# Hand-over between attention/mLSTM, FFN-up and FFN-down: per-tag PSUM pools, ordered SP loads, staged residual reload, later squares and spills

A Trainium2 kernel in Tile, reviewed for correctness before it was run.

## The reference

~~~python
import jax, jax.numpy as jnp
from jax import lax
import numpy as np
D_MODEL = 1024
BATCH = 1
SEQ = 1024
DEPTH = 2
N_MIXERS = 2
N_MLSTM_LAYERS = (DEPTH + N_MIXERS - 1) // N_MIXERS
N_ATTN_LAYERS = DEPTH // N_MIXERS
MLSTM_HEADS = 4
MLSTM_QK_DIM = D_MODEL // (2 * MLSTM_HEADS)
MLSTM_V_DIM = D_MODEL // MLSTM_HEADS
MLSTM_CHUNK = 128
MLSTM_N_GATES = 4 * MLSTM_HEADS
MLSTM_IN_WIDTH = 2 * MLSTM_HEADS * MLSTM_QK_DIM + 2 * D_MODEL + MLSTM_N_GATES
FGATE_BIAS_LO = 3.0
FGATE_BIAS_HI = 6.0
ATTN_HEAD_DIM = 64
ATTN_Q_HEADS = D_MODEL // ATTN_HEAD_DIM
ATTN_KV_HEADS = 4
ATTN_GROUP = ATTN_Q_HEADS // ATTN_KV_HEADS
WINDOW = 128
ATTN_BLOCK = 128
ATTN_IN_WIDTH = (ATTN_Q_HEADS + 2 * ATTN_KV_HEADS) * ATTN_HEAD_DIM
ROPE_THETA = 10000.0
D_FF = -(-(8 * D_MODEL) // (3 * 256)) * 256
EPS = 1e-6
kernel_name = "bidir_mlstm_swa_hybrid_trunk"
def rmsnorm(x, w):
    xf = x.astype(jnp.float32)
    y = xf * lax.rsqrt(jnp.mean(xf * xf, axis=-1, keepdims=True) + EPS)
    return (y * w.astype(jnp.float32)).astype(x.dtype)
def rope(x, positions):
    half = x.shape[-1] // 2
    inv_freq = ROPE_THETA ** (-jnp.arange(half, dtype=jnp.float32) / half)
    ang = positions.astype(jnp.float32)[..., None] * inv_freq
    cos = jnp.cos(ang)[:, :, None, :]
    sin = jnp.sin(ang)[:, :, None, :]
    xf = x.astype(jnp.float32)
    x1, x2 = xf[..., :half], xf[..., half:]
    return jnp.concatenate([x1 * cos - x2 * sin, x2 * cos + x1 * sin], axis=-1)
def mlstm_chunkwise(q, k, v, log_i, log_f):
    B, H, S, dk = q.shape
    dv = v.shape[-1]
    L = MLSTM_CHUNK
    NC = S // L
    q = q.reshape(B, H, NC, L, dk)
    k = k.reshape(B, H, NC, L, dk)
    v = v.reshape(B, H, NC, L, dv)
    log_i = log_i.reshape(B, H, NC, L)
    b = jnp.cumsum(log_f.reshape(B, H, NC, L), axis=-1)
    b_last = b[..., -1]
    a = b_last[..., None] - b + log_i
    a_max = jnp.max(a, axis=-1)
    w = jnp.exp(a - a_max[..., None])
    kv_chunk = jnp.einsum('bhcl,bhcld,bhcle->bhcde', w, k, v)
    k_chunk = jnp.einsum('bhcl,bhcld->bhcd', w, k)
    def step(carry, xs):
        C, n, m = carry
        kv_c, k_c, bl_c, am_c = xs
        m_new = jnp.maximum(bl_c + m, am_c)
        s_prev = jnp.exp(bl_c + m - m_new)
        s_cur = jnp.exp(am_c - m_new)
        C_new = s_prev[..., None, None] * C + s_cur[..., None, None] * kv_c
        n_new = s_prev[..., None] * n + s_cur[..., None] * k_c
        return (C_new, n_new, m_new), (C, n, m)
    init = (jnp.zeros((B, H, dk, dv), jnp.float32),
            jnp.zeros((B, H, dk), jnp.float32),
            jnp.zeros((B, H), jnp.float32))
    xs = (jnp.moveaxis(kv_chunk, 2, 0), jnp.moveaxis(k_chunk, 2, 0),
          jnp.moveaxis(b_last, 2, 0), jnp.moveaxis(a_max, 2, 0))
    _, (C_prev, n_prev, m_prev) = lax.scan(step, init, xs)
    C_prev = jnp.moveaxis(C_prev, 0, 2)
    n_prev = jnp.moveaxis(n_prev, 0, 2)
    m_prev = jnp.moveaxis(m_prev, 0, 2)
    tril = jnp.tril(jnp.ones((L, L), dtype=bool))
    D = b[..., :, None] - b[..., None, :] + log_i[..., None, :]
    D = jnp.where(tril, D, -jnp.inf)
    g = b + m_prev[..., None]
    m_t = jnp.maximum(g, jnp.max(D, axis=-1))
    s = jnp.einsum('bhcld,bhcsd->bhcls', q, k) * jnp.exp(D - m_t[..., None])
    inter = jnp.exp(g - m_t)
    num = (jnp.einsum('bhcls,bhcse->bhcle', s, v)
           + inter[..., None] * jnp.einsum('bhcld,bhcde->bhcle', q, C_prev))
    den = jnp.sum(s, axis=-1) + inter * jnp.einsum('bhcld,bhcd->bhcl', q, n_prev)
    den = jnp.maximum(jnp.abs(den), jnp.exp(-m_t))
    return (num / den[..., None]).reshape(B, H, S, dv)
def mlstm_mixer(h, w_in, b_gate, norm_w, w_out):
    B, S, _ = h.shape
    H, dk, dv = MLSTM_HEADS, MLSTM_QK_DIM, MLSTM_V_DIM
    proj = h @ w_in
    o1 = H * dk
    o2 = 2 * H * dk
    o3 = o2 + D_MODEL
    o4 = o3 + D_MODEL
    q = proj[..., :o1].reshape(B, S, H, dk).transpose(0, 2, 1, 3).astype(jnp.float32) * (dk ** -0.5)
    k = proj[..., o1:o2].reshape(B, S, H, dk).transpose(0, 2, 1, 3).astype(jnp.float32)
    v = proj[..., o2:o3].reshape(B, S, H, dv).transpose(0, 2, 1, 3).astype(jnp.float32)
    o_gate = jax.nn.sigmoid(proj[..., o3:o4].astype(jnp.float32))
    gates = (proj[..., o4:] + b_gate).astype(jnp.float32)
    gates = gates.reshape(B, S, 4, H).transpose(2, 0, 3, 1)
    i_fwd, f_fwd, i_bwd, f_bwd = gates[0], gates[1], gates[2], gates[3]
    h_fwd = mlstm_chunkwise(q, k, v, i_fwd, jax.nn.log_sigmoid(f_fwd))
    flip = lambda t: t[:, :, ::-1]
    h_bwd = flip(mlstm_chunkwise(flip(q), flip(k), flip(v), flip(i_bwd),
                                 flip(jax.nn.log_sigmoid(f_bwd))))
    hs = h_fwd + h_bwd
    hs = hs * lax.rsqrt(jnp.mean(hs * hs, axis=-1, keepdims=True) + EPS)
    hs = hs.transpose(0, 2, 1, 3).reshape(B, S, H * dv) * norm_w.astype(jnp.float32)
    return (hs * o_gate).astype(h.dtype) @ w_out
def window_attn_mixer(h, positions, w_in, sink, w_out):
    B, S, _ = h.shape
    Hq, Hkv, G, hd, L = ATTN_Q_HEADS, ATTN_KV_HEADS, ATTN_GROUP, ATTN_HEAD_DIM, ATTN_BLOCK
    NB = S // L
    proj = h @ w_in
    q = proj[..., :Hq * hd].reshape(B, S, Hq, hd)
    k = proj[..., Hq * hd:(Hq + Hkv) * hd].reshape(B, S, Hkv, hd)
    v = proj[..., (Hq + Hkv) * hd:].reshape(B, S, Hkv, hd)
    q = rope(q, positions).reshape(B, NB, L, Hkv, G, hd)
    k = rope(k, positions)
    def band(t):
        tp = jnp.pad(t, ((0, 0), (L, L), (0, 0), (0, 0))).reshape(B, NB + 2, L, Hkv, hd)
        return jnp.concatenate([tp[:, :-2], tp[:, 1:-1], tp[:, 2:]], axis=2)
    k_band = band(k)
    v_band = band(v).astype(jnp.float32)
    scores = jnp.einsum('bcqhgd,bckhd->bchgqk', q, k_band) * (hd ** -0.5)
    qi = jnp.arange(L)
    kj = jnp.arange(3 * L)
    in_window = jnp.abs(kj[None, :] - L - qi[:, None]) <= WINDOW
    k_pos = jnp.arange(NB)[:, None] * L - L + kj[None, :]
    k_valid = (k_pos >= 0) & (k_pos < S)
    mask = in_window[None, :, :] & k_valid[:, None, :]
    scores = jnp.where(mask[None, :, None, None], scores, -jnp.inf)
    sink_l = sink.astype(jnp.float32).reshape(Hkv, G)[None, None, :, :, None]
    m = jnp.maximum(jnp.max(scores, axis=-1), sink_l)
    p = jnp.exp(scores - m[..., None])
    denom = jnp.sum(p, axis=-1) + jnp.exp(sink_l - m)
    out = jnp.einsum('bchgqk,bckhd->bcqhgd', p, v_band)
    out = out / denom.transpose(0, 1, 4, 2, 3)[..., None]
    return out.reshape(B, S, Hq * hd).astype(h.dtype) @ w_out
def swiglu(h, w_in, w_out):
    gu = h @ w_in
    gate, up = gu[..., :D_FF], gu[..., D_FF:]
    return (jax.nn.silu(gate) * up) @ w_out
def setup_inputs(seed: int = 0) -> dict:
    key = jax.random.key(seed)
    ks = jax.random.split(key, 16)
    f32 = jnp.float32
    def w(k, shape, fan_in):
        return jax.random.normal(k, shape, f32) * (fan_in ** -0.5)
    x = jax.random.normal(ks[0], (BATCH, SEQ, D_MODEL), f32)
    positions = jnp.broadcast_to(jnp.arange(SEQ, dtype=jnp.int32), (BATCH, SEQ))
    norm_mix_w = 1.0 + 0.02 * jax.random.normal(ks[1], (DEPTH, D_MODEL), f32)
    norm_ffn_w = 1.0 + 0.02 * jax.random.normal(ks[2], (DEPTH, D_MODEL), f32)
    norm_final_w = 1.0 + 0.02 * jax.random.normal(ks[3], (D_MODEL,), f32)
    mlstm_w_in = w(ks[4], (N_MLSTM_LAYERS, D_MODEL, MLSTM_IN_WIDTH), D_MODEL)
    fbias = jnp.linspace(FGATE_BIAS_LO, FGATE_BIAS_HI, MLSTM_HEADS, dtype=f32)
    base = jnp.stack([jnp.zeros_like(fbias), fbias, jnp.zeros_like(fbias), fbias], axis=0)
    mlstm_b_gate = (base[None] + 0.1 * jax.random.normal(ks[5], (N_MLSTM_LAYERS, 4, MLSTM_HEADS), f32)
                    ).reshape(N_MLSTM_LAYERS, MLSTM_N_GATES)
    mlstm_norm_w = 1.0 + 0.02 * jax.random.normal(ks[6], (N_MLSTM_LAYERS, D_MODEL), f32)
    mlstm_w_out = w(ks[7], (N_MLSTM_LAYERS, D_MODEL, D_MODEL), D_MODEL)
    attn_w_in = w(ks[8], (N_ATTN_LAYERS, D_MODEL, ATTN_IN_WIDTH), D_MODEL)
    attn_sink = 0.5 * jax.random.normal(ks[9], (N_ATTN_LAYERS, ATTN_Q_HEADS), f32)
    attn_w_out = w(ks[10], (N_ATTN_LAYERS, ATTN_Q_HEADS * ATTN_HEAD_DIM, D_MODEL), ATTN_Q_HEADS * ATTN_HEAD_DIM)
    ffn_w_in = w(ks[11], (DEPTH, D_MODEL, 2 * D_FF), D_MODEL)
    ffn_w_out = w(ks[12], (DEPTH, D_FF, D_MODEL), D_FF)
    return {"x": x, "positions": positions, "norm_mix_w": norm_mix_w, "norm_ffn_w": norm_ffn_w,
            "norm_final_w": norm_final_w, "mlstm_w_in": mlstm_w_in, "mlstm_b_gate": mlstm_b_gate,
            "mlstm_norm_w": mlstm_norm_w, "mlstm_w_out": mlstm_w_out, "attn_w_in": attn_w_in,
            "attn_sink": attn_sink, "attn_w_out": attn_w_out, "ffn_w_in": ffn_w_in,
            "ffn_w_out": ffn_w_out}
def reference(x, positions, norm_mix_w, norm_ffn_w, norm_final_w, mlstm_w_in, mlstm_b_gate,
              mlstm_norm_w, mlstm_w_out, attn_w_in, attn_sink, attn_w_out, ffn_w_in, ffn_w_out):
    for i in range(DEPTH):
        j = i // N_MIXERS
        hn = rmsnorm(x, norm_mix_w[i])
        if i % N_MIXERS == 0:
            x = x + mlstm_mixer(hn, mlstm_w_in[j], mlstm_b_gate[j], mlstm_norm_w[j], mlstm_w_out[j])
        else:
            x = x + window_attn_mixer(hn, positions, attn_w_in[j], attn_sink[j], attn_w_out[j])
        x = x + swiglu(rmsnorm(x, norm_ffn_w[i]), ffn_w_in[i], ffn_w_out[i])
    return rmsnorm(x, norm_final_w)
_drawn_inputs = setup_inputs
def setup_inputs(seed=0):
    import zlib
    import numpy as np
    out = dict(_drawn_inputs(seed))
    spreads = {}
    factors = {'norm_ffn_w': 2.905,
     'norm_final_w': 8.987,
     'mlstm_norm_w': 4.691,
     'attn_sink': 64.0,
     'attn_w_in': 2.725,
     'attn_w_out': 2.731}
    for name, (base, spread) in spreads.items():
        noise = np.random.default_rng([zlib.crc32(name.encode()), seed]).standard_normal(out[name].shape)
        drawn = base * np.exp(spread * noise) if base else spread * noise
        out[name] = __import__('jax').numpy.asarray(drawn.astype(out[name].dtype))
    for name, factor in factors.items():
        out[name] = (out[name] * factor).astype(out[name].dtype)
    return out
~~~

## The kernel before

This version passed the check below.

Parts that the change does not touch are left out, as marked.

~~~python
import math
from contextlib import ExitStack, contextmanager
from fractions import Fraction
import numpy as np
import concourse.bass as bass
import concourse.tile as tile
from concourse import mybir
from concourse._compat import with_exitstack
from concourse.masks import make_identity
F32 = mybir.dt.float32
F32R = mybir.dt.float32r
I32 = mybir.dt.int32
AF = mybir.ActivationFunctionType
ALU = mybir.AluOpType
PSUM = bass.MemoryType.PSUM
DRAM = bass.MemoryType.DRAM
P = 128
S = 1024
D = 1024
KT = D // P
HALF = 512
NH = 4
DV = 256
VX = DV + 2
NC = 8
DFF = 2816
NF = DFF // P
EPS = 1e-6
NEG = -3.0e38
SLAB = 2 * S
UNIT = 1032
N_UNITS = 46
FF_CHUNKS = ((0, 6), (6, 14), (14, 22))
D_ORDER = (0, 4, 1, 5, 2, 6, 3, 7)
AHEAD = 2
NQ = 20
MAGIC = 12582912.0
TWO_PI = 6.283185307179586
def _pieces(n, bits):
    rest = Fraction("6.28318530717958647692528676655900576839433879875021164194988918461563281257")
    out = []
    for _ in range(n):
        step = Fraction(2) ** (math.floor(math.log2(float(rest))) - bits + 1)
        q = (rest / step).__floor__() * step
        out.append(float(q))
        rest -= q
    return out
# ... lines 48 to 65 left out
class Trunk:
    def __init__(self, ctx, tc, h):
        self.tc, self.nc, self.h = tc, tc.nc, h
        self.n = 0
        pool = lambda name, bufs: ctx.enter_context(tc.tile_pool(name=name, bufs=bufs))
        self.const = pool("const", 1)
        self.sl = pool("sl", N_UNITS)
        dram = ctx.enter_context(tc.tile_pool(name="keep", bufs=1, space=DRAM))
        self.ykeep = [dram.tile([P, SLAB], F32, name=f"ykeep{i}") for i in range(6)]
        self.hkeep = [[dram.tile([P, S], F32, name=f"hkeep{i}_{f}") for f in range(NF)] for i in range(2)]
        self.gkeep = dram.tile([4, NH, S], F32, name="gkeep")
        self.xkeep = dram.tile([P, KT, S], F32, name="xkeep")
        self.rkeep = dram.tile([4, 64, P], F32, name="rkeep")
        self.bounce = [dram.tile([4, 4, 32, S], F32, name=f"bounce{i}") for i in range(5)]
        self.pending = None
        self.cut_tiles = []
        self.tiles = self.feed(self.sources())
    def nm(self, s):
        self.n += 1
        return f"{s}_{self.n}"
    @contextmanager
    def phase(self, name, n_t2, banks, spare=False):
        tc = self.tc
        with tc.tile_pool(name=name, bufs=2) as tmp:
            with tc.tile_pool(name=name + "p", bufs=2, space=PSUM) as ps:
                self.tmp, self.n_t2, self.ps, self.banks, self.spare = tmp, n_t2, ps, banks, spare
                yield
    def unit(self, dtype=F32, name="slab"):
        return self.sl.tile([P, UNIT], dtype, name=self.nm(name), tag="unit")[:, :S]
    def slab(self, dtype=F32, name="slab"):
        return Pair([self.unit(dtype, name) for _ in range(2)])
    def t(self, shape, dtype, tag, bufs):
        return self.tmp.tile(shape, dtype, name=self.nm(tag), tag=tag, bufs=bufs)
    def t2(self, dtype=F32):
        return self.t([P, HALF], dtype, "t2", self.n_t2)
    def bank(self, tag):
        return self.ps.tile([P, HALF], F32, name=self.nm(tag), tag=tag, bufs=self.banks[tag])
    def setup(self):
        nc, c = self.nc, self.const
        self.nw = c.tile([P, 6, KT], F32, name="nw")
        nc.sync.dma_start(self.nw, self.h["norms"])
        next(self.tiles)
        self.ident = c.tile([P, P], F32, name="ident")
        make_identity(nc, self.ident)
        self.ones_r = c.tile([P, P], F32R, name="ones")
        self.ones = self.ones_r.bitcast(F32)
        nc.vector.memset(self.ones, 1.0)
        self.mhalf = c.tile([P, NC], F32, name="mhalf")
        nc.vector.memset(self.mhalf, -0.5)
    def sources(self):
        h = self.h
        cols = lambda src: [src[:, o:o + D] for o in range(0, src.shape[-1], D)]
        out = [h["m_gate"]]
        for u in list(range(3 * NH - 2)) + [3 * NH - 1, 3 * NH - 2]:
            out += cols(h["m_in"][u])
# ... lines 121 to 123 left out
        for i in range(2):
            for f in range(NF):
                ffn[i] += cols(h["ffn_in"][i, f])
            for f0, f1 in FF_CHUNKS:
                ffn[i] += [h["ffn_out"][i, d, :, f0 * P:f1 * P] for d in range(KT)]
        att = []
        for u in range(6):
# ... lines 131 to 134 left out
    def feed(self, srcs):
        def load(i):
            if i >= len(srcs):
                return
            n = srcs[i].shape[-1]
            raw = self.unit(name="raw")[:, :n]
            self.nc.sync.dma_start(raw, srcs[i])
            ready.append((raw, n))
        ready = []
        load(0)
        yield
        for j in range(1, AHEAD):
            load(j)
        for i in range(len(srcs)):
            load(i + AHEAD)
            yield ready.pop(0)
    def cut(self, fast=False):
        nc = self.nc
        r, n = next(self.tiles)
        hi, lo = self.unit(F32R, "wh")[:, :n], self.unit(F32R, "wl")[:, :n]
        m = n // 2 if fast else n
        for o in range(0, n, m):
            c = slice(o, o + m)
            nc.scalar.activation(hi[:, c], r[:, c], AF.Copy)
            (nc.vector if fast else nc.gpsimd).tensor_tensor(lo[:, c], r[:, c], hi[:, c].bitcast(F32), op=ALU.subtract)
        return hi, lo
    def w(self, fast=False):
        return self.cut_tiles.pop() if self.cut_tiles else self.cut(fast=fast)
    def ahead(self):
        if not self.cut_tiles:
            self.cut_tiles.append(self.cut())
    def split(self, hi, lo, src, eng=None):
        self.nc.scalar.activation(hi, src, AF.Copy)
        (eng or self.nc.vector).tensor_tensor(lo, src, hi.bitcast(F32), op=ALU.subtract)
    def split_scaled(self, hi, lo, src, scale):
        self.nc.scalar.activation(hi, src, AF.Copy, scale=scale)
        self.nc.vector.scalar_tensor_tensor(
            lo, src, scale, hi.bitcast(F32), op0=ALU.mult, op1=ALU.subtract
        )
    def mm3(self, out, pairs, start=True, stop=True):
        jobs = three(pairs)
        for i, (l, r) in enumerate(jobs):
# ... lines 177 to 179 left out
            )
    def product(self, pairs, done, n, rows=P, cols=HALF, bank="mm"):
        st = {}
        def part(i):
            if i == 0:
                p = pairs()
                st["ps"] = self.bank(bank)[:rows, :cols]
                st["jobs"] = three(p[:-1]) + three(p[-1:])
            jobs = st["jobs"]
            for j in range(len(jobs) * i // n, len(jobs) * (i + 1) // n):
                l, r = jobs[j]
                self.nc.tensor.matmul(st["ps"], lhsT=l, rhs=r, start=j == 0, stop=j == len(jobs) - 1)
            if i == n - 1:
                done(st["ps"])
        return [lambda i=i: part(i) for i in range(n)]
    def load_x(self, src):
        self.x = [self.unit(name="x") for _ in range(KT)]
        for half in range(2):
            o = slice(half * HALF, (half + 1) * HALF)
            for d in range(KT):
                self.nc.sync.dma_start(self.x[d][:, o], src[:, d, o])
    def keep_x(self, d):
        self.nc.scalar.dma_start(self.xkeep[:, d, :], self.x[d])
    def xv(self, d, half):
        return self.x[d][:, half * HALF:(half + 1) * HALF]
    def xt(self, d, t, n):
        return self.x[d][:, t:t + n]
    def norm_begin(self, which, kind="plain"):
        self.which = which
        self.seen = [0, 0]
        self.kind = kind
        self.R = self.const.tile([P, S], F32, name=self.nm("R"), tag="R", bufs=1)
        self.rcol = self.const.tile([P, NC], F32, name=self.nm("rcol"), tag="rcol", bufs=1)
        if kind == "plain":
            self.hn = [[None] * KT for _ in range(2)]
        if kind == "forms":
            self.forms = []
    def hnv(self, k, half):
        o = half * HALF
        return self.hn[0][k][:, o:o + HALF], self.hn[1][k][:, o:o + HALF]
    def norm_split(self, d, half):
        if half == 0:
            for i, name in enumerate(("hnh", "hnl")):
                self.hn[i][d] = self.unit(F32R, name)
        self.split_scaled(*self.hnv(d, half), self.xv(d, half), self.nw[:, self.which, d:d + 1])
    def norm_square(self, d, half):
# ... lines 226 to 233 left out
        nc.scalar.activation(sq, x, AF.Square)
        eng = nc.vector if n == KT - 1 else nc.gpsimd
        eng.tensor_tensor(acc, acc, sq, op=ALU.add)
    def norm_square_row(self, d):
        nc = self.nc
        if not self.seen[0]:
            nc.scalar.activation(self.R, self.x[d], AF.Square)
        else:
            sq = self.unit(name="sq")
            nc.scalar.activation(sq, self.x[d], AF.Square)
            nc.vector.tensor_tensor(self.R, self.R, sq, op=ALU.add)
        self.seen = [n + 1 for n in self.seen]
    def norm_half(self, half):
        V = self.nc.vector
        for d in range(KT):
            self.norm_split(d, half)
        q = [self.unit(name="sq") for _ in range(4)]
        for d in range(KT):
            o = d % 2 * HALF
            self.nc.scalar.activation(q[d // 2][:, o:o + HALF], self.xv(d, half), AF.Square)
# ... lines 254 to 260 left out
    def norm_forms(self, i):
        nc = self.nc
        V, A, G = nc.vector, nc.scalar, nc.gpsimd
        xa, xb = self.x[i], self.x[i + 4]
        wa, wb = (self.nw[:, self.which, d:d + 1] for d in (i, i + 4))
        lo_, hi_ = slice(0, HALF), slice(HALF, S)
        f1 = self.unit(F32R, "f1")
        self.split_scaled(f1[:, lo_], f1[:, hi_], xa[:, lo_], wa)
        pair = lambda n: (self.unit(F32R, n + "h"), self.unit(F32R, n + "l"))
        f23 = pair("f23")
        self.split_scaled(*f23, xb, wb)
        f12 = pair("f12")
        ya = self.unit(name="ya")
        A.activation(ya, xa, AF.Copy, scale=wa)
        t12, t34 = self.unit(name="t12"), self.unit(name="t34")
        V.tensor_tensor(t12[:, lo_], ya[:, hi_], ya[:, lo_], op=ALU.subtract)
        V.scalar_tensor_tensor(t12[:, hi_], xb[:, hi_], wb, t12[:, lo_], op0=ALU.mult, op1=ALU.subtract)
        V.scalar_tensor_tensor(t34[:, lo_], xb[:, hi_], wb, ya[:, hi_], op0=ALU.mult, op1=ALU.subtract)
        V.scalar_tensor_tensor(t34[:, hi_], xb[:, lo_], wb, t12[:, hi_], op0=ALU.mult, op1=ALU.subtract)
        self.split(*f12, t12)
        f34 = pair("f34")
        self.split(*f34, t34)
        two = lambda f, c: (f[0][:, c], f[1][:, c])
        self.forms.append({
            "b11": (f1[:, lo_], f1[:, hi_]), "b21": two(f23, lo_), "b22": two(f23, hi_),
            "t1": two(f12, lo_), "t2": two(f12, hi_), "t3": two(f34, lo_), "t4": two(f34, hi_),
        })
    def rsqrt(self, out, ss, n, tag, w):
        nc = self.nc
        v, g = (self.t([P, NC], F32, tag + x, 1)[:, :w] for x in "vg")
        nc.vector.tensor_scalar(v, ss, 1.0 / n, EPS, op0=ALU.mult, op1=ALU.add)
        nc.gpsimd.tensor_tensor(out, v, self.mhalf[:, :w], op=ALU.pow)
        for _ in range(2):
            nc.vector.scalar_tensor_tensor(g, out, -0.5, out, op0=ALU.mult, op1=ALU.mult)
            nc.vector.tensor_tensor(g, g, v, op=ALU.mult)
            nc.vector.scalar_tensor_tensor(out, g, 1.5, out, op0=ALU.add, op1=ALU.mult)
    def norm_sums(self, half):
# ... lines 298 to 343 left out
    def last_out(self, t, n):
# ... lines 345 to 354 left out
        R = self.R[:, t:t + n]
        for k in range(KT):
            if k in late:
                nc.gpsimd.tensor_tensor(f[k], f[k], R, op=ALU.mult)
            else:
                nc.vector.scalar_tensor_tensor(f[k], self.xt(k, t, n), w[k], rb, op0=ALU.mult, op1=ALU.mult)
            (nc.scalar if k % 2 else nc.sync).dma_start(self.h["out"][:, k, t:t + n], f[k])
    def norm_end(self):
        sums = lambda: [self.norm_sums(half) for half in range(2)]
# ... lines 364 to 372 left out
    def dense_pairs(self, w, half, m=P):
        hi, lo = w
        return [((hi[:, k * m:(k + 1) * m], lo[:, k * m:(k + 1) * m]), self.hnv(k, half)) for k in range(KT)]
    def dense(self, w, half, m=P, bank="mm"):
        box = []
        for f in self.product(lambda: self.dense_pairs(w, half, m), box.append, 1, rows=m, bank=bank):
            f()
        return box[0]
    def v_parts(self, done):
        st = {}
        def part(c, j, n, i):
            if (c, j, i) == (0, 0, 0):
                st["w"] = [self.w(True), self.w(True)]
            half, o = c // 4, (c % 4) * P
            if j == 0 and i == 0:
                st[c] = self.bank("mm")[:, :DV]
            w = st["w"][j]
            pairs = []
            for k in range(4):
                x, e = self.hnv(4 * j + k, half), k * DV
                pairs.append(((x[0][:, o:o + P], x[1][:, o:o + P]), (w[0][:, e:e + DV], w[1][:, e:e + DV])))
            jobs = three(pairs)
            for a in range(len(jobs) * i // n, len(jobs) * (i + 1) // n):
# ... lines 396 to 399 left out
            if j == 1 and i == n - 1:
                done(c, st[c])
        order = [(0, 0), (1, 0), (0, 1), (1, 1)] + [(c, j) for c in range(2, NC) for j in range(2)]
        return [lambda c=c, j=j, i=i: part(c, j, 2, i) for c, j in order for i in range(2)]
    def left(self):
        V = self.nc.vector
        g, u = next(self.tiles)[0], next(self.tiles)[0]
        lo_, hi_ = slice(0, HALF), slice(HALF, S)
        a11, a12, a21, a22 = g[:, lo_], g[:, hi_], u[:, lo_], u[:, hi_]
        wide = (lambda: self.t([P, S], F32, "s", 3)) if self.spare else (lambda: self.unit(name="s"))
        s12, s34 = wide(), wide()
        pair = lambda n: (self.unit(F32R, n + "h"), self.unit(F32R, n + "l"))
        two = lambda f, c: (f[0][:, c], f[1][:, c])
        out = {}
        def one():
            wa = pair("wa")
            self.split(*wa, g)
            out["a11"], out["a12"] = two(wa, lo_), two(wa, hi_)
            V.tensor_tensor(s12[:, lo_], a21, a22, op=ALU.add)
            V.tensor_tensor(s12[:, hi_], s12[:, lo_], a11, op=ALU.subtract)
        def two_():
            V.tensor_tensor(s34[:, lo_], a11, a21, op=ALU.subtract)
            V.tensor_tensor(s34[:, hi_], a12, s12[:, hi_], op=ALU.subtract)
            wc = pair("wc")
            self.split(*wc, s34)
            out["s3"], out["s4"] = two(wc, lo_), two(wc, hi_)
        def three_():
            wb = pair("wb")
            self.split(*wb, s12)
            out["s1"], out["s2"] = two(wb, lo_), two(wb, hi_)
        def four():
            wd = self.unit(F32R, "wd")
            out["a22"] = (wd[:, lo_], wd[:, hi_])
            self.split(*out["a22"], a22)
        return out, [one, two_, three_, four]
    def seven(self, out, ps, left, right, start=True, stop=True, ks=range(4)):
        jobs = []
        for k in ks:
            c = slice(k * P, (k + 1) * P)
            l, r = out[left], self.forms[k][right]
            jobs += three([((l[0][:, c], l[1][:, c]), r)])
        for j, (l, r) in enumerate(jobs):
            self.nc.tensor.matmul(
                ps, lhsT=l, rhs=r, start=start and j == 0, stop=stop and j == len(jobs) - 1, skip_group_check=True,
            )
    def ffn_up(self, i):
        nc = self.nc
        V, A, G = nc.vector, nc.scalar, nc.gpsimd
        cur, self.first = self.first, None
        self.hs = {}
        for f in range(NF):
            if f + 1 < NF:
                nxt, todo = self.left()
            else:
                nxt, todo = None, [self.ahead] + [lambda k=k: self.hidden(i, k) for k in range(3)]
            more = lambda: todo.pop(0)() if todo else None
            hs = self.unit(name="hs")
            R0, R1 = self.Rv(0), self.Rv(1)
            rest = dict(start=False, ks=range(3, 4)) if f == 0 else {}
            if f == 0:
                pa, pe, pb, pc, pd = (self.bank("mm") for _ in range(5))
                for ps, l, r in ((pa, "a11", "b11"), (pe, "s4", "b22"), (pb, "s2", "t2"), (pc, "s1", "t1"), (pd, "a22", "t4")):
                    self.seven(cur, ps, l, r, stop=False, ks=range(3))
            else:
                pa = self.bank("mm")
            self.seven(cur, pa, "a11", "b11", **rest)
            p1 = self.t2()
            A.activation(p1, pa, AF.Copy)
            if f:
                pe = self.bank("mm")
            self.seven(cur, pe, "s4", "b22", **rest)
            self.settle()
            more()
            self.seven(cur, pa, "a12", "b21", start=False)
            if f:
                pb = self.bank("mm")
            self.seven(cur, pb, "s2", "t2", **rest)
            u2 = self.t2()
            V.tensor_tensor(u2, pb, p1, op=ALU.add)
            if f:
                pc = self.bank("mm")
            self.seven(cur, pc, "s1", "t1", **rest)
            self.settle()
# ... lines 483 to 487 left out
            V.tensor_tensor(u2, pe, u2, op=ALU.add)
            V.tensor_tensor(u2, u2, R1, op=ALU.mult)
            A.activation(u2, u2, AF.Silu)
            G.tensor_tensor(u2, u2, R1, op=ALU.mult)
            more()
            self.seven(cur, pb, "s3", "t3", start=False)
            u3 = self.t2()
            V.tensor_tensor(u3, pb, p1, op=ALU.add)
            c22 = self.t2()
            V.tensor_tensor(c22, pc, u3, op=ALU.add)
            V.tensor_tensor(hs[:, HALF:], u2, c22, op=ALU.mult)
            more()
            if f:
                pd = self.bank("mm")
            self.seven(cur, pd, "a22", "t4", **rest)
            V.tensor_tensor(u3, pd, u3, op=ALU.add)
            V.tensor_tensor(hs[:, :HALF], g0, u3, op=ALU.mult)
            more()
            nc.scalar.dma_start(self.hkeep[i][f], hs)
            cur = nxt
    def hidden(self, i, f):
        raw = self.unit(name="hraw")
        self.nc.sync.dma_start(raw, self.hkeep[i][f])
        self.hs[f] = self.unit(F32R, "hh"), self.unit(F32R, "hl")
        self.split(*self.hs[f], raw)
    def ffn_down(self, i, which, final=False, spill=None, side=()):
        nc = self.nc
        V = nc.vector
        side = iter(side)
        hs = self.hs
        for f in range(len(hs), FF_CHUNKS[0][1]):
            self.hidden(i, f)
        self.ahead()
        self.load_x(self.xkeep)
        for ci, (f0, f1) in enumerate(FF_CHUNKS):
            last = ci == len(FF_CHUNKS) - 1
            if last:
                self.norm_begin(which, "final" if final else "plain")
            ahead = [] if last else list(range(*FF_CHUNKS[ci + 1]))
            def product(po, w, t, n):
                jobs = []
                for k in range(f1 - f0):
                    c = slice(k * P, (k + 1) * P)
                    jobs += three([((w[0][:, c], w[1][:, c]), tuple(h[:, t:t + n] for h in hs[f0 + k]))])
                for j, (l, r) in enumerate(jobs):
                    nc.tensor.matmul(po, lhsT=l, rhs=r, start=j == 0, stop=j == len(jobs) - 1)
            if last and final:
                ws = []
                parts = ((0, HALF), (HALF, 256), (HALF + 256, 256))
                for j, (t, n) in enumerate(parts):
                    for d in range(KT):
                        if j == 0:
                            ws.append(self.w())
                        po = self.bank("mm")[:, :n]
                        product(po, ws[d], t, n)
                        self.last_add(d, t, n, po)
                        if j and d == 0:
                            self.last_sums(*parts[j - 1])
                        if j and d == 2:
                            self.last_out(*parts[j - 1])
                self.last_sums(*parts[-1])
                self.last_out(*parts[-1])
                return
            for d in range(KT):
                w = self.w()
                for half in range(2):
                    po = self.bank("mm")
                    product(po, w, half * HALF, HALF)
                    if half == 0:
                        self.ahead()
                    x = self.xv(d, half)
                    V.tensor_tensor(x, x, po, op=ALU.add)
                    if last:
                        self.norm_add(d, half)
                if ahead:
                    self.hidden(i, ahead.pop(0))
                if ci < 2:
                    for _ in range(3):
                        next(side, None)
                if last and spill is not None:
                    self.keep_x(d)
        self.norm_end()
    def out_pair(self, ys, last=False):
        nc = self.nc
        st = {}
        def piece(e, half):
            d = D_ORDER[e]
            def pairs():
                if e % 2 == 0 and half == 0:
                    st["w"] = self.w()
                if e % 2 == 1 and half == 0 and not (last and e == KT - 1):
                    self.ahead()
                w = st["w"]
                c = (e % 2) * HALF
                return [
                    (
                        (w[0][:, c + (2 * j + k) * P:c + (2 * j + k + 1) * P], w[1][:, c + (2 * j + k) * P:c + (2 * j + k + 1) * P]),
                        (y[half][:, k * HALF:(k + 1) * HALF], y[half][:, S + k * HALF:S + (k + 1) * HALF]),
                    )
                    for j, y in enumerate(ys) for k in range(2)
                ]
            def done(po):
                x = self.xv(d, half)
                nc.vector.tensor_tensor(x, x, po, op=ALU.add)
                if last and e % 2 and half:
                    i = e // 2
                    if i == 2:
                        self.first, todo = self.left()
                        for f in todo:
                            f()
                    self.norm_forms(i)
                    for k in (i, i + 4):
                        self.norm_square_row(k)
                        self.keep_x(k)
            return self.product(pairs, done, 6)
        return sum((piece(e, half) for e in range(KT) for half in range(2)), [])
    def take_back(self, kept, y):
        raw = self.slab()
        for j in range(2):
            self.nc.sync.dma_start(raw[:, j * S:(j + 1) * S], kept[:, j * S:(j + 1) * S])
        def halves():
            for half in range(2):
                t = self.slab(F32R)
                for j in range(2):
                    o = j * HALF
                    self.split(
                        t[:, o:o + HALF], t[:, S + o:S + o + HALF],
                        raw[:, j * S + half * HALF:j * S + (half + 1) * HALF], self.nc.vector if j else self.nc.gpsimd,
                    )
                y.append(t)
        return halves
    def gates(self):
        nc, h, c = self.nc, self.h, self.rows_pool
        V, A, T = nc.vector, nc.scalar, nc.tensor
        w = self.w()
        bg = c.tile([16, 1], F32, name="bg")
        A.dma_start(bg, h["bgate"])
        rows = self.rows_pool.tile([P, SLAB], F32R, name="rows")
        nc.gpsimd.memset(rows.bitcast(F32), 0.0)
        E = self.t2()[:, :P]
# ... lines 628 to 633 left out
        self.sel = c.tile([P, P], F32R, name="sel")
        V.tensor_copy(self.sel, E)
        gr = self.slab()
        Q = 64
        yield
        ps = []
        for half in range(2):
            ps.append(self.dense(w, half, 16, "pn"))
            yield
        for half in range(2):
            d = gr[:16, half * HALF:(half + 1) * HALF]
            V.tensor_tensor(d, ps[half], self.Rv(half)[:16], op=ALU.mult)
            V.tensor_scalar(d, d, bg, None, op0=ALU.add)
        A.dma_start(self.gkeep.rearrange("k h s -> (k h) s"), gr[:16, :S])
# ... lines 648 to 651 left out
        for dst, j in ((F, 2), (I, 0)):
            nc.sync.dma_start(dst, self.gkeep[j:j + 2].rearrange("d h (c l) -> (d h c) l", l=P))
        yield
        V.scalar_tensor_tensor(a, F, -1.0, F, op0=ALU.mult, op1=ALU.max)
        A.activation(e, a, AF.Exp, scale=-1.0)
# ... lines 657 to 673 left out
        u = tl[:Q, 10 * P:13 * P].rearrange("p (j l) -> p j l", l=P)
        V.tensor_tensor(u[:, 0], I, b, op=ALU.subtract)
        cm = z
        scan(cm, self.ones[:Q], u[:, 0], ALU.mult, ALU.max)
        sm = c.tile([Q, 6], F32, name="msmall")
# ... lines 679 to 682 left out
        V.tensor_tensor(am, bl, cl, op=ALU.add)
        yield
        pt = self.bank("mx")
        T.transpose(pt[0:1, 0:Q], bl, self.ident[:Q, :Q])
        T.transpose(pt[0:1, Q:2 * Q], am, self.ident[:Q, :Q])
# ... lines 688 to 727 left out
        self.col = c.tile([P, 3, Q], F32, name="col")
# ... lines 729 to 734 left out
        self.sp = c.tile([P, Q], F32, name="sp")
        V.tensor_copy(self.sp, pd[:, :Q])
    def cidx(self, c, d, hh):
        return 32 * d + hh * NC + c
    def m_in(self, hh, t):
        nc, h = self.nc, self.h
        V, A = nc.vector, nc.scalar
        st = {}
        def feature(unit, w, half):
            dst = lambda: t["qk" if unit == 0 else "so"][:, w * S + half * HALF:w * S + (half + 1) * HALF]
            def pairs():
# ... lines 746 to 751 left out
                return self.dense_pairs(st[w], half)
            def done(ps):
                if unit == 0 and w == 0:
                    V.scalar_tensor_tensor(
# ... lines 756 to 762 left out
        def value(c, ps):
            if c == 0:
                t["vx"] = [[], []]
            if c % 4 == 0:
                for i, val in ((0, 1.0), (1, 0.0)):
                    vx = self.sl.tile([P, 4, VX], F32R, name=self.nm("vx"), tag="unit")
# ... lines 769 to 778 left out
    def m_mix(self, hh, st, keep):
        nc = self.nc
        V, A, G, T = nc.vector, nc.scalar, nc.gpsimd, nc.tensor
# ... lines 782 to 930 left out
    def mlstm(self):
        nc, h = self.nc, self.h
        with ExitStack() as es:
            self.rows_pool = es.enter_context(self.tc.tile_pool(name="rows", bufs=1))
# ... lines 935 to 977 left out
    def rope_tables(self):
        nc = self.nc
        V, A = nc.vector, nc.scalar
        self.cos, self.sin, ang, kh, r1, kl = (self.unit() for _ in range(6))
        invf = self.const.tile([P, 1], F32, name="invf")
# ... lines 983 to 1025 left out
    def rope_in(self, u, scale, pre=None):
        nc = self.nc
        V, G = nc.vector, nc.gpsimd
# ... lines 1029 to 1055 left out
        def dense(w, half):
            def pairs():
# ... lines 1058 to 1068 left out
                return self.dense_pairs(st["w"], half)
            def done(ps):
                if w:
                    second(half, ps)
# ... lines 1073 to 1093 left out
    def attn_values(self):
        def value(c, ps):
            if c == 0:
                self.vt = [
# ... lines 1098 to 1109 left out
    def attn_soft(self, g, b, st):
        nc = self.nc
        V, A, G, T = nc.vector, nc.scalar, nc.gpsimd, nc.tensor
# ... lines 1113 to 1154 left out
    def attn_pv(self, g, b, st):
        nc = self.nc
        V, A, G = nc.vector, nc.scalar, nc.gpsimd
# ... lines 1158 to 1165 left out
        t = self.R[:64, :HALF]
        A.activation(t, po[64:128], AF.Copy)
        o = self.R[:, HALF + b % 2 * 256:HALF + b % 2 * 256 + 256]
        for par in range(2):
# ... lines 1170 to 1174 left out
        if g < 2:
            keep = self.ykeep[3 + g].rearrange("p (j t) -> p j t", j=2)
            nc.sync.dma_start(keep[:, :, b * P:(b + 1) * P], o2)
        else:
            c = (b % 4) * P
            if c == 0:
                self.y23[g - 2].append(self.slab(F32R))
            yy = [u.rearrange("p (j t) -> p j t", j=2)[:, :, c:c + P] for u in self.y23[g - 2][b // 4].tiles]
            self.split(*yy, o2, G)
    def attn_setup(self):
        nc = self.nc
        V, G = nc.vector, nc.gpsimd
        mask = self.mask = self.const.tile([P, 3 * P], F32, name="mask")
# ... lines 1188 to 1195 left out
        )
        raw = self.t([P, 16], F32, "sink", 1)
        nc.sync.dma_start(raw, self.h["sink"])
        self.sink, self.nsink = (self.const.tile([P, 16], F32, name=n) for n in ("sink", "nsink"))
        V.tensor_copy(self.sink, raw)
        V.tensor_scalar(self.nsink, raw, -1.0, None, op0=ALU.mult)
    def attn(self):
        nc = self.nc
        def tables():
            for half in range(2):
                for tab in (self.cos, self.sin):
                    tb = tab[:, half * HALF:(half + 1) * HALF]
                    (nc.gpsimd if half else nc.vector).tensor_tensor(tb, tb, self.Rv(half), op=ALU.mult)
        with self.phase("a", 6, dict(mm=3, sc=2, tp=2, mx=1)):
            self.qst, self.ks, self.y23 = {}, {}, [[], []]
            weave(self.rope_in(1, -0.125, tables))
# ... lines 1212 to 1228 left out
            for i in range(n + 3):
# ... lines 1230 to 1239 left out
                        backs[j] = self.take_back(self.ykeep[3 + j], y01[j])
                    if i == (14, NQ + 1)[j]:
                        backs[j]()
                if i == NQ:
                    self.load_x(self.xkeep)
                (i0, n0), (i1, n1) = [(p, q) for p, q in zip(plan, plan[1:]) if p[0] <= i < q[0]][0]
                k = n0 + (n1 - n0) * (i + 1 - i0) // (i1 - i0)
                fill, nq = qs[nq:k], k
                if i > NQ:
                    k = len(outs) * (i - NQ) // (n + 2 - NQ)
                    fill, no = fill + outs[no:k], k
                weave([lambda m=m: [f() for f in m] for m in main], fill)
            self.norm_begin(3, "forms")
            weave(self.out_pair(self.y23, True))
            self.norm_end()
    def run(self):
        self.setup()
        self.mlstm()
        with self.phase("f0", 9, dict(mm=6, mx=2), True):
            self.attn_setup()
            self.ffn_up(0)
            self.ffn_down(0, 2, spill=self.xkeep, side=self.rope_tables())
        self.attn()
        with self.phase("f1", 9, dict(mm=6, mx=2), True):
            self.ffn_up(1)
            self.ffn_down(1, 4, final=True)
@with_exitstack
def trunk(ctx: ExitStack, tc: tile.TileContext, h):
    Trunk(ctx, tc, h).run()
def _pack(w):
    k, n = w.shape[0] // P, w.shape[1]
    return w.reshape(k, P, n).transpose(1, 0, 2).reshape(P, k * n)
def _two(a, b):
    return np.concatenate([_pack(a), _pack(b)], axis=1)
def _pack_out(wo):
    w = wo.reshape(2, 4, P, KT, P)[:, :, :, list(D_ORDER)].reshape(2, 4, P, 2, 4, P).transpose(0, 3, 2, 4, 1, 5)
    return np.ascontiguousarray(w).reshape(4, P, 2 * D)
def arrange(inp):
    g = lambda n: np.asarray(inp[n])
    out = {}
    out["x"] = np.ascontiguousarray(g("x")[0].T.reshape(KT, P, S).transpose(1, 0, 2))
    out["pos"] = np.ascontiguousarray(g("positions").reshape(1, S))
    j = np.arange(P) % 32
    out["invf"] = (np.float64(10000.0) ** (-j / 32.0)).astype(np.float32).reshape(P, 1)
    col = lambda v: v.reshape(KT, P).T
    nm, nf = g("norm_mix_w"), g("norm_ffn_w")
    out["norms"] = np.ascontiguousarray(np.stack(
        [col(nm[0]), col(nf[0]), col(nm[1]), col(nf[1]), col(g("norm_final_w")), col(g("mlstm_norm_w")[0])],
        axis=1,
    ))
# ... lines 1290 to 1295 left out
    units = []
    for hh in range(NH):
        units.append(_two(w[:, hh * P:(hh + 1) * P], w[:, 512 + hh * P:512 + (hh + 1) * P]))
        o = 2048 + hh * DV
        units.append(_two(w[:, o:o + P], w[:, o + P:o + DV]))
        wv = w[:, 1024 + hh * DV:1024 + (hh + 1) * DV]
        units.append(_two(wv[:512], wv[512:]))
    out["m_in"] = np.stack(units)
    out["m_out"] = _pack_out(g("mlstm_w_out")[0])
# ... lines 1305 to 1315 left out
    out["ffn_in"] = np.ascontiguousarray(
        fi.reshape(2, KT, P, 2, NF, P).transpose(0, 4, 2, 3, 1, 5)
    ).reshape(2, NF, P, 2 * D)
    out["ffn_out"] = np.ascontiguousarray(
        fo.reshape(2, NF, P, KT, P).transpose(0, 3, 2, 1, 4)
    ).reshape(2, KT, P, NF * P)
    return out
def kernel(**inputs):
    import concourse.bacc as bacc
    from concourse.bass_utils import run_bass_kernel_spmd
    nc = bacc.Bacc("TRN2", target_bir_lowering=False, num_devices=1, dynamic_dma_scratch_size=1024)
    arrays, h = {}, {}
    for name, a in arrange(inputs).items():
        arrays[f"in_{name}_dram"] = a
        h[name] = nc.dram_tensor(
            f"in_{name}_dram", a.shape, mybir.dt.from_np(a.dtype), kind="ExternalInput"
        ).ap()
    h["out"] = nc.dram_tensor("out_0_dram", (P, KT, S), F32, kind="ExternalOutput").ap()
    with tile.TileContext(nc) as tc:
        trunk(tc, h)
    r = run_bass_kernel_spmd(nc, [arrays], core_ids=[0])
# ... lines 1337 to 1339 left out
~~~

## The change

The change tightens the seams around the feed-forward layers. Each PSUM tag gets its own pool, so a new phase can claim banks tag by tag instead of waiting for one shared pool. The last FFN-up trip already fetches five hidden tiles, SP loads are kept in written order through the first FFN-down chunk, and the residual arrives one row tile at a time. The squares and spills of rows 2 and 6 move behind the last form set, so that FFN-up can start sooner.

~~~diff
--- before.py
+++ after.py
@@ -1,6 +1,6 @@
 import math
-from contextlib import ExitStack, contextmanager
+from contextlib import ExitStack, contextmanager, nullcontext
 from fractions import Fraction
 import numpy as np
 import concourse.bass as bass
 import concourse.tile as tile
@@ -85,12 +85,14 @@
         return f"{s}_{self.n}"
     @contextmanager
     def phase(self, name, n_t2, banks, spare=False):
         tc = self.tc
-        with tc.tile_pool(name=name, bufs=2) as tmp:
-            with tc.tile_pool(name=name + "p", bufs=2, space=PSUM) as ps:
-                self.tmp, self.n_t2, self.ps, self.banks, self.spare = tmp, n_t2, ps, banks, spare
-                yield
+        with tc.tile_pool(name=name, bufs=2) as tmp, ExitStack() as es:
+            ps = {
+                tag: es.enter_context(tc.tile_pool(name=name + tag, bufs=n, space=PSUM)) for tag, n in banks.items()
+            }
+            self.tmp, self.n_t2, self.ps, self.banks, self.spare = tmp, n_t2, ps, banks, spare
+            yield
     def unit(self, dtype=F32, name="slab"):
         return self.sl.tile([P, UNIT], dtype, name=self.nm(name), tag="unit")[:, :S]
     def slab(self, dtype=F32, name="slab"):
         return Pair([self.unit(dtype, name) for _ in range(2)])
@@ -98,9 +100,9 @@
         return self.tmp.tile(shape, dtype, name=self.nm(tag), tag=tag, bufs=bufs)
     def t2(self, dtype=F32):
         return self.t([P, HALF], dtype, "t2", self.n_t2)
     def bank(self, tag):
-        return self.ps.tile([P, HALF], F32, name=self.nm(tag), tag=tag, bufs=self.banks[tag])
+        return self.ps[tag].tile([P, HALF], F32, name=self.nm(tag), tag=tag, bufs=self.banks[tag])
     def setup(self):
         nc, c = self.nc, self.const
         self.nw = c.tile([P, 6, KT], F32, name="nw")
         nc.sync.dma_start(self.nw, self.h["norms"])
@@ -197,8 +199,12 @@
         for half in range(2):
             o = slice(half * HALF, (half + 1) * HALF)
             for d in range(KT):
                 self.nc.sync.dma_start(self.x[d][:, o], src[:, d, o])
+    def fetch_x(self, d):
+        if d < KT:
+            self.x.append(self.unit(name="x"))
+            self.nc.sync.dma_start(self.x[d], self.xkeep[:, d])
     def keep_x(self, d):
         self.nc.scalar.dma_start(self.xkeep[:, d, :], self.x[d])
     def xv(self, d, half):
         return self.x[d][:, half * HALF:(half + 1) * HALF]
@@ -443,16 +449,20 @@
                 ps, lhsT=l, rhs=r, start=start and j == 0, stop=stop and j == len(jobs) - 1, skip_group_check=True,
             )
     def ffn_up(self, i):
         nc = self.nc
+        self.order = ExitStack()
         V, A, G = nc.vector, nc.scalar, nc.gpsimd
         cur, self.first = self.first, None
         self.hs = {}
         for f in range(NF):
+            if f + 1 == NF:
+                self.order.enter_context(self.tc.manual_schedule(engines={mybir.EngineType.SP}))
             if f + 1 < NF:
                 nxt, todo = self.left()
             else:
-                nxt, todo = None, [self.ahead] + [lambda k=k: self.hidden(i, k) for k in range(3)]
+                nxt, todo = None, [lambda k=k: self.hidden(i, *k) for k in ((0,), (1, 2), (3,), (4,))]
+                self.ahead()
             more = lambda: todo.pop(0)() if todo else None
             hs = self.unit(name="hs")
             R0, R1 = self.Rv(0), self.Rv(1)
             rest = dict(start=False, ks=range(3, 4)) if f == 0 else {}
@@ -502,24 +512,29 @@
             self.seven(cur, pd, "a22", "t4", **rest)
             V.tensor_tensor(u3, pd, u3, op=ALU.add)
             V.tensor_tensor(hs[:, :HALF], g0, u3, op=ALU.mult)
             more()
-            nc.scalar.dma_start(self.hkeep[i][f], hs)
+            with self.tc.issue_after(self.hi.ins) if nxt is None else nullcontext():
+                nc.scalar.dma_start(self.hkeep[i][f], hs)
             cur = nxt
-    def hidden(self, i, f):
-        raw = self.unit(name="hraw")
-        self.nc.sync.dma_start(raw, self.hkeep[i][f])
-        self.hs[f] = self.unit(F32R, "hh"), self.unit(F32R, "hl")
-        self.split(*self.hs[f], raw)
+    def hidden(self, i, *fs):
+        for f in fs:
+            raw = self.unit(name="hraw")
+            self.nc.sync.dma_start(raw, self.hkeep[i][f])
+            hi, lo = self.hs[f] = self.unit(F32R, "hh"), self.unit(F32R, "hl")
+            self.hi = self.nc.scalar.activation(hi, raw, AF.Copy)
+            self.nc.vector.tensor_tensor(lo, raw, hi.bitcast(F32), op=ALU.subtract)
     def ffn_down(self, i, which, final=False, spill=None, side=()):
         nc = self.nc
         V = nc.vector
         side = iter(side)
         hs = self.hs
         for f in range(len(hs), FF_CHUNKS[0][1]):
             self.hidden(i, f)
         self.ahead()
-        self.load_x(self.xkeep)
+        self.x = []
+        for d in range(2):
+            self.fetch_x(d)
         for ci, (f0, f1) in enumerate(FF_CHUNKS):
             last = ci == len(FF_CHUNKS) - 1
             if last:
                 self.norm_begin(which, "final" if final else "plain")
@@ -558,13 +573,17 @@
                     x = self.xv(d, half)
                     V.tensor_tensor(x, x, po, op=ALU.add)
                     if last:
                         self.norm_add(d, half)
+                if ci == 0:
+                    self.fetch_x(d + 2)
                 if ahead:
                     self.hidden(i, ahead.pop(0))
                 if ci < 2:
                     for _ in range(3):
                         next(side, None)
+                if (ci, d) == (0, KT - 1):
+                    self.order.close()
                 if last and spill is not None:
                     self.keep_x(d)
         self.norm_end()
     def out_pair(self, ys, last=False):
@@ -595,11 +614,12 @@
                         self.first, todo = self.left()
                         for f in todo:
                             f()
                     self.norm_forms(i)
-                    for k in (i, i + 4):
-                        self.norm_square_row(k)
-                        self.keep_x(k)
+                    for j in ((0,), (1,), (), (2, 3))[i]:
+                        for k in (j, j + 4):
+                            self.norm_square_row(k)
+                            self.keep_x(k)
             return self.product(pairs, done, 6)
         return sum((piece(e, half) for e in range(KT) for half in range(2)), [])
     def take_back(self, kept, y):
         raw = self.slab()
@@ -1254,14 +1274,14 @@
             self.norm_end()
     def run(self):
         self.setup()
         self.mlstm()
-        with self.phase("f0", 9, dict(mm=6, mx=2), True):
+        with self.phase("f0", 9, dict(mx=2, mm=6), True):
             self.attn_setup()
             self.ffn_up(0)
             self.ffn_down(0, 2, spill=self.xkeep, side=self.rope_tables())
         self.attn()
-        with self.phase("f1", 9, dict(mm=6, mx=2), True):
+        with self.phase("f1", 9, dict(mx=2, mm=6), True):
             self.ffn_up(1)
             self.ffn_down(1, 4, final=True)
 @with_exitstack
 def trunk(ctx: ExitStack, tc: tile.TileContext, h):
~~~

## The check

The check is the build for the chip, then a run in the instruction-level simulator with its race detector on. The run must end, and the outputs must be finite and agree with the reference within bounds. The ways it can end:

A. it passes
B. a data race: two accesses to the same memory (SBUF, PSUM or DRAM) that nothing orders, a PSUM bank conflict among them
C. a semaphore race: a wait that different increments can meet, or an increment or clear that is not ordered with a wait and can change what the wait sees
D. deadlock or hang: instructions wait on each other for ever, whether the build finds the cycle, the simulator stops, or the run times out
E. NaN or inf turns up in an output or on the way
F. wrong values: finite, but they differ from the reference by more than the check allows
G. a read of memory that was never written or still holds another tile's data, or an access out of bounds
H. the build refuses the kernel: no space, an operand or instruction that the hardware rules do not allow, or a check of the builder such as low-precision accumulation
I. the chip stops the program with an error

## The review, before the run

**Slots of the 46-deep `unit` tag (highest risk).**

`out_pair` now holds `x[2]` and `x[6]` until `i == 3`. Between `i == 2` and `i == 3` the live units are:
- x rows 2, 6, 3, 7: 4
- y slabs: 2×2×2 = 8
- the weight pair for e = 6, 7: 2
- prefetched raws: 2
- three form sets: 21
- `left()` results: 7

That is 44. `norm_forms(3)` peaks at about 8, because `ya` dies before `f12` is written and `t12` before `f34`. The y and weight units (10) are freed by matmuls that need nothing from `norm_forms(3)`. Afterwards 28 + 7 + 4 + 2 plus up to four `sq` gives 45. The peak at `norm_forms(2)` was about 45 before the change and still is.

Last FFN-up trip: 28 forms + 7 left units + 2 raws + 1 new raw + 2 cut + 1 old `hs` = 41 before `hidden(0)`, and 44 with its three tiles. By the code point of `hidden(1, 2)` the products on `b11`, `b21`, `b22`, `t1` and `t2` have freed up to 20 form units and 4 left units. None of those products waits for a hidden tile.

FFN-down: chunk 0 now holds fewer x tiles than before. From chunk 1 on the counts are the old ones.

**SP order.** `manual_schedule(engines={mybir.EngineType.SP})` opens at `f + 1 == NF` and closes at `(ci, d) == (0, KT - 1)`. Both trunk layers take that path, since the early-return branch runs only on the last chunk. The visible SP loads inside are weight raws, `hkeep[0..13]` and x rows. Every `hkeep` tile read there was written by an earlier FFN-up trip, and none is `hkeep[21]`. The x loads need only `keep_x` writes from `out_pair`. These loads fill `unit` tiles, whose first writes already follow code order, so the SP order adds no new order among the visible loads.

**`issue_after(self.hi.ins)`.** Four `more()` calls are visible, and `todo` has four entries. The last is `hidden(4)`, so `self.hi` is its ScalarE copy when the `hkeep[21]` store is traced on the same engine. That copy does not depend on the store or on `hs` 21. No cycle.

**Indices of the staged reload.** `fetch_x(0)` and `fetch_x(1)` come first, then `fetch_x(d + 2)` after trip d of chunk 0. Row d is present when `self.xv(d, half)` reads it, and `if d < KT` stops 8 and 9. `range(len(hs), FF_CHUNKS[0][1])` now covers only f = 5, and `ahead` still gives 6..13 over eight trips.

**DRAM.** The Trainium skill's page "DMA: Bandwidth & Descriptors" says that sharing a queue does not order dependent DMAs; a completion wait does. `xkeep` and `hkeep` are framework-tracked DRAM tiles, so write-then-read is tracked. The later `keep_x(d)` rewrite of `xkeep` also follows the fetch through `x[d]`.

**PSUM.** `bank` now indexes `self.ps[tag]`, with the same tags and counts. The f phases use 2 + 6 = 8 banks and attention uses 3 + 2 + 2 + 1 = 8. Each `bank` tile has its own bank, so a `start` cannot clear the bits of a group in another tile, which the skill's "PSUM — Partial Sum Buffer" page says happens per bank and quadrant. The five open groups at `f == 0` fit in `mm=6`. Old and new pools overlap in address only after the old one closes, and the allocator tracks that.

**Numerics.** Squares accumulate in the order 0, 4, 1, 5, 2, 6, 3, 7, exactly as before. `hidden` performs the same split on the same engines. The weight feed order is unchanged: `ahead()` moves earlier within the same trip, and the call in `ffn_down` stays a no-op.

**Least trust.** The semantics of `manual_schedule` over a region that also waits for slots, and any omitted line that calls `self.ps.tile` directly, which would now fail on a dict. SP loads inside the unseen `rope_tables` body are the other unknown.

Chances: A 0.81, B 0.03, C 0.01, D 0.06, E 0.01, F 0.02, G 0.01, H 0.04, I 0.01.

Forecast: A

## The result

The version passed the check. It also gave the right result on a Trainium2 chip.

## Why

The version passed with the race detector on, and the chip gave the right result. No run with a part left out is shown, so what follows is traced from the code. Each "slip" below was not run.

**Residual reload.** The list `self.x` is built by `append`, so a row's index is the order of the calls. `for d in range(2)` appends rows 0 and 1. Then `self.fetch_x(d + 2)` runs after each trip d of chunk 0, so rows 2 to 7 are appended after trips 0 to 5, and `if d < KT` turns 8 and 9 into nothing. Row d is therefore at index d before `x = self.xv(d, half)` uses it. With `range(1)` the append for row 2 after trip 0 would make a list of two, and `self.x[d]` inside `fetch_x(2)` would fail at once with an index error in Python.

**Rows 2 and 6.** `((0,), (1,), (), (2, 3))[i]` gives squares in the order 0, 4, 1, 5, 2, 6, 3, 7. That is the old order, so the sum in `self.R` keeps its rounding. Each row is still squared once and stored once by `keep_x(k)`. Had 2 been dropped from the last tuple, the sum would lack two rows and `xkeep` would keep stale or unwritten rows there.

**DRAM.** `fetch_x` reads `xkeep` rows that `keep_x` wrote from the scalar queue. The skill's page "DMA: Bandwidth & Descriptors" says that dependent DMAs need a completion wait. `xkeep` and `hkeep` are pool tiles, so the framework generates those waits from the access history, and the race detector found nothing.

**The last store.** `self.tc.issue_after(self.hi.ins)` puts the `hkeep[21]` store behind the latest hidden copy. Four `more()` calls are visible and `todo` has four entries, so by these lines that copy belongs to hidden tile 4. The load for it reads `hkeep[4]`, stored by an earlier trip. The copy needs neither the store nor the `hs` slot that the store releases: in code order the products on the forms come earlier, and they free slots without it. A copy of hidden tile 21 could not have served here, since that load needs the store.

**SP order.** The ordered region opens at `f + 1 == NF` and closes at `(0, KT - 1)`. Its visible loads are weights, hidden tiles 0 to 13 and residual rows. The `hkeep` and `xkeep` stores that they wait for come earlier in code order, and so do the slot releases that were traced. Hidden tile 21 is loaded only after the region has closed.

**Slots.** Holding rows 2 and 6 longer gives about 44 live `unit` tiles between the second and third `norm_forms` calls counted from zero. The third call needs more than the remaining two slots, but the y and weight tiles have had their last matmul by then and return ten. In FFN-down, chunk 0 starts with fewer residual tiles and ends with the same eight, so it never holds more residual tiles than before.

**PSUM.** The f phases use 2 + 6 banks and attention 3 + 2 + 2 + 1. Each `bank` call takes a whole bank tile, so no `start` flag reaches the bits of a group in another tile. A ninth bank would have been refused for space.

**Not settled.** The evidence does not show whether `manual_schedule` or `issue_after` is needed, how tight the slots are in the actual schedule, what `rope_tables` issues on SP, or whether the kernel became faster.

## On a chip

Beyond a simulator pass, a chip run could still meet other DMA and engine timing, on which an ordering missing from the waits might show. The chip returned the right result, which samples some timings and does not prove every ordering. Nothing shown gives the run time, so the gain in speed is open.

## The review in hindsight

The forecast of A was right. The deciding step was checking that nothing delayed waits on something later: "Every `hkeep` tile read there was written by an earlier FFN-up trip, and none is `hkeep[21]`", together with "That copy does not depend on the store or on `hs` 21."

The slot work was also sound. It counted 44 tiles between `i == 2` and `i == 3`, put the next call's peak at about eight, and named the ten tiles freed by matmuls that need nothing from that call. The staged reload was closed by listing the rows fetched before each use.

The two places it trusted least, `manual_schedule` and a possible direct `self.ps.tile` call, caused no failure. The passing build rules out the second on any path that is executed. Nothing shown explains how `manual_schedule` behaves when a slot is short, so that doubt was met by the result and not by a line of code.

## What to carry to other kernels

When a change moves loads, spills or releases, list for each moved instruction what it waits for, and check that every such thing comes earlier in code order and is not released by a later step of the same chain. When tiles live longer, recount the shared slots at the new peak and name the readers that free the missing ones. When a list is filled in stages, check that each index exists and holds the right row before its first use. Keep an accumulation's order when its steps are postponed, so that the numbers do not move.
